# A change to a kernel

A Trainium2 kernel in Tile. Each change is traced through the code before it is run; then its result is given, and at the end why.

## The inputs

From the reference program:

~~~python
D_MODEL = 1024
BATCH = 1
SEQ = 512
DEPTH = 2
N_A_LAYERS = DEPTH // 2
N_B_LAYERS = DEPTH - N_A_LAYERS
N_HEADS = 16
HEAD_DIM = 64
N_KV_GROUPS = 4
HEADS_PER_GROUP = N_HEADS // N_KV_GROUPS
D_FF = 4 * D_MODEL
CONV_WIDTH = 3
CMP_BLOCK = 32
CMP_STRIDE = 16
SEL_BLOCK = 64
SEL_TOP_N = 16
WINDOW = 512
PHI_HIDDEN = 256
N_BUCKETS = 32
MAX_DISTANCE = 128
Q_BLOCK = 128
EPS = 1e-6
NEG_INF = -1e30
FORCED_SCORE = 1e9
kernel_name = "yoco_shortconv_nsa_hybrid"
_drawn_inputs = setup_inputs
def setup_inputs(seed: int = 0) -> dict:
    key = jax.random.key(seed)
    ks = jax.random.split(key, 22)
    f32 = jnp.float32
    D, H, G, dh = D_MODEL, N_HEADS, N_KV_GROUPS, HEAD_DIM
    def nrm(k, shape, scale):
        return jax.random.normal(k, shape, f32) * scale
    return {
        "x": nrm(ks[0], (BATCH, SEQ, D), 1.0),
        "rel_bias": nrm(ks[1], (N_BUCKETS, H), 0.5),
        "norm_mix": 1.0 + nrm(ks[2], (DEPTH, D), 0.1),
        "norm_mlp": 1.0 + nrm(ks[3], (DEPTH, D), 0.1),
        "mlp_w1": nrm(ks[4], (DEPTH, D, D_FF), D ** -0.5),
        "mlp_w2": nrm(ks[5], (DEPTH, D_FF, D), 0.5 * D_FF ** -0.5),
        "a_w_in": nrm(ks[6], (N_A_LAYERS, D, 3 * D), D ** -0.5),
        "a_conv_w": nrm(ks[7], (N_A_LAYERS, CONV_WIDTH, D), CONV_WIDTH ** -0.5),
        "a_w_out": nrm(ks[8], (N_A_LAYERS, D, D), D ** -0.5),
        "kv_norm": 1.0 + nrm(ks[9], (D,), 0.1),
        "w_kv": nrm(ks[10], (D, 6 * G * dh), D ** -0.5),
        "cmp_pe_k": nrm(ks[11], (CMP_BLOCK, dh), 0.1),
        "cmp_pe_v": nrm(ks[12], (CMP_BLOCK, dh), 0.1),
        "phi_k_w1": nrm(ks[13], (CMP_BLOCK * dh, PHI_HIDDEN), (CMP_BLOCK * dh) ** -0.5),
        "phi_k_w2": nrm(ks[14], (PHI_HIDDEN, dh), PHI_HIDDEN ** -0.5),
        "phi_v_w1": nrm(ks[15], (CMP_BLOCK * dh, PHI_HIDDEN), (CMP_BLOCK * dh) ** -0.5),
        "phi_v_w2": nrm(ks[16], (PHI_HIDDEN, dh), PHI_HIDDEN ** -0.5),
        "b_w_qg": nrm(ks[17], (N_B_LAYERS, D, H * dh + 3 * H), D ** -0.5),
        "b_w_o": nrm(ks[18], (N_B_LAYERS, H * dh, D), (H * dh) ** -0.5),
        "final_norm": 1.0 + nrm(ks[19], (D,), 0.1),
    }
def setup_inputs(seed=0):
    import zlib
    import numpy as np
    out = dict(_drawn_inputs(seed))
    spreads = {}
    factors = {'kv_norm': 3.348, 'cmp_pe_k': 8.0, 'cmp_pe_v': 3.63}
    for name, (base, spread) in spreads.items():
        noise = np.random.default_rng([zlib.crc32(name.encode()), seed]).standard_normal(out[name].shape)
        drawn = base * np.exp(spread * noise) if base else spread * noise
        out[name] = __import__('jax').numpy.asarray(drawn.astype(out[name].dtype))
    for name, factor in factors.items():
        out[name] = (out[name] * factor).astype(out[name].dtype)
    return out
~~~

## The kernel

This version passes the check below. Parts that the changes do not touch are left out, as marked.

~~~python
import math
from contextlib import contextmanager, nullcontext, ExitStack
import numpy as np
import concourse.bass as bass
import concourse.tile as tile
from concourse import mybir
from concourse._compat import with_exitstack
F32 = mybir.dt.float32
F16 = mybir.dt.float16
AF = mybir.ActivationFunctionType
OP = mybir.AluOpType
PSUM = bass.MemoryType.PSUM
DRAM = bass.MemoryType.DRAM
S, D, F, H, G, DH = 512, 1024, 4096, 16, 4, 64
# ... lines 15 to 23 left out
SP = 1024.0
# ... lines 25 to 29 left out
EXT = PAD + S
TW = 528
def onehot_buckets():
    dist = np.arange(S).astype(np.int32)
# ... lines 34 to 59 left out
class Plan:
# ... lines 61 to 63 left out
    LOOK = {"PE": 60.0, "DVE": 150.0, "ACT": 150.0, "POOL": 0.0, "SP": 0.0}
    HOP = {"PE": 55.0, "DVE": 36.0, "ACT": 36.0, "POOL": 60.0, "SP": 28.0}
    def __init__(self, nc, tc):
        self.tc, self.active = tc, False
        self.engines = {"PE": nc.tensor, "ACT": nc.scalar, "DVE": nc.vector, "POOL": nc.gpsimd, "SP": nc.sync}
# ... lines 69 to 105 left out
    def hold(self, name, op, args, kwargs):
# ... lines 107 to 113 left out
        t = {"e": name, "op": op, "args": args, "kw": kwargs, "deps": set(), "order": set(), "n": len(self.tasks),
             "ns": self.cost(name, op, args, kwargs, out, ins), "key": len(self.tasks),
             "two": {"DVE": "POOL", "POOL": "DVE"}.get(name) if "dma" not in op and sum(
# ... lines 117 to 148 left out
                if same and (not w or t["e"] == "PE"):
                    t["order"].add(m)
                else:
                    t["deps"].add(m)
        self.tiles[name].append((t["n"], write, box))
    def cost(self, name, op, args, kwargs, out, ins):
        n = max(self.count(a) for a in out + ins)
        if name == "PE":
            n = self.count(out[0])
            if op == "transpose":
                return max(84.0, n / 128 * 109)
# ... lines 160 to 165 stand in the diff
            return 50 + 0.8 * n
        slope, base = self.SLOPE[name], self.BASE[name]
        if op == "tensor_copy" and ins[0].dtype == F16:
            slope *= 0.35
        if out[0].ap[0][1] <= 64 and n > 256:
            base += 110
        elif name == "DVE" and op == "scalar_tensor_tensor" and any(self.count(a) == 1 for a in ins):
            base += 60
        if op == "tensor_tensor" and ins and list(ins[0].ap)[-1][0] == 16:
            slope *= 1.75
        return base + slope * n + (189 if kwargs.get("accum_out") is not None else 0) + (
            20 if op == "tensor_tensor_reduce" else 0)
# ... lines 178 to 184 stand in the diff
        after = [[] for _ in tasks]
        left = []
        for n, shift in self.shifts.pop(0) if self.shifts else ():
            tasks[n]["key"] += shift
        for t in tasks:
            t["order"] -= t["deps"]
            d = t["deps"] | t["order"]
            left.append(len(d))
            for m in d:
                after[m].append(t["n"])
        free = {e: 0.0 for e in self.engines}
        free.update(self.late)
        self.dma = 0.0
# ... lines 198 to 201 left out
        def enter(n):
            t = tasks[n]
            at = max([0.0] + [end[m] + self.HOP[t["e"]] for m in t["deps"]] + [begun[m] for m in t["order"]])
            ready[t["e"]].append((at, t["key"], n))
# ... lines 206 to 209 left out
        while len(order) < len(tasks):
            best = None
            for e, r in ready.items():
                if not r:
                    continue
                r_ = [(max(at, held.get(tasks[n]["two"], 0.0)), key, n, at) for at, key, n in r]
                now = max(free[e], min(r_)[0])
                k = min((key, n, at, was) for at, key, n, was in r_ if at <= now + self.LOOK[e])
# ... lines 218 to 220 left out
            now, key, e, n, at = best
            ready[e].remove((at, key, n))
            t = tasks[n]
            begun[n] = now
            if e == "PE" and now < self.slow:
                t["ns"] *= 2
            free[e] = now + t["ns"]
            if t["two"]:
                held[e] = free[e]
            end[n] = self.land(t, now) if "dma" in t["op"] else now + t["ns"] + self.TAIL[e]
# ... lines 231 to 241 left out
class Slots:
    def __init__(self, pool):
        self.pool, self.kept, self.turn = pool, {}, {}
    def tile(self, shape, dtype, name, bufs=1):
        k = self.turn[name] = self.turn.get(name, -1) + 1
        at = name, k % bufs
        if at not in self.kept:
            self.kept[at] = self.pool.tile(list(shape), dtype, name=f"{name}{at[1]}" if bufs > 1 else name, bufs=1)
        return self.kept[at]
# ... lines 251 to 265 left out
def body(ctx, tc, x, rel_bias, norm_mix, norm_mlp, mlp_w1, mlp_w2, a_w_in, a_conv_w, a_w_out,
# ... lines 267 to 270 left out
    PE, ACT, DVE, POOL, SPQ = (plan.engine(e) for e in ("PE", "ACT", "DVE", "POOL", "SP"))
# ... lines 272 to 279 left out
    def bank(tag, shape=(128, 512)):
        n = {"a": 2, "b": 2, "c": 2, "d": 1, "e": 1}[tag]
        if plan.active:
            at = tag, turns.get(tag, 0) % n
            turns[tag] = at[1] + 1
            if at not in banks:
                banks[at] = psum.tile(list(shape), F32, name=tag, bufs=n)
            return banks[at]
        return psum.tile(list(shape), F32, name=tag, bufs=n)
# ... lines 289 to 292 left out
    def acc():
        turn[0] += 1
        return bank("aabbcc"[turn[0] % 6])
    pieces = []
    def cols(w, c0, n, scale, k0=0, kn=8):
        pieces.append((w[k0 * 128:(k0 + kn) * 128, c0:c0 + n].rearrange("(c p) n -> p c n", p=128),
                       (kn, n), scale))
# ... lines 300 to 323 left out
    def block(w, c0, scale=SW, k0=0, kn=8):
        for k in range(k0, k0 + kn, 4):
            cols(w, c0, 256, scale, k, 4)
# ... lines 327 to 340 left out
    PIECE = 1024
# ... lines 342 to 378 left out
    W_SUMS = ((OP.add, 4, 0, 2), (OP.subtract, 5, 4, 1), (OP.subtract, 6, 1, 0), (OP.subtract, 7, 3, 5))
    R_SUMS = ((OP.subtract, 4, 0, 1), (OP.subtract, 5, 2, 4), (OP.subtract, 6, 2, 0), (OP.subtract, 7, 3, 5))
    PRODUCTS = ((1, 1), (3, 3), (5, 5), (6, 6), (4, 4), (7, 2), (2, 7))
    staged, ready = {}, {}
    pos = {"dma": 0, "cv": 0, "use": 0}
    def blocked(i):
        return pieces[i][1] is None
    def load_piece(first=None):
        i = pos["dma"]
        if i >= len(pieces):
            return
        if i in early or i in made:
            pos["dma"] += 1
            return
        src, shape, sc = pieces[i]
        if shape is None:
            t = wk[0].tile([128, PIECE2], F32, name="wst2", bufs=NS2[0])
            for k, u in enumerate(src):
                if len(u.shape) == 4:
                    for j in range(2):
                        at = k * PIECE + j * 256
                        SPQ.dma_start(t[:, at:at + 256].rearrange("p (j n) -> p j n", j=2), u[:, j])
                else:
                    SPQ.dma_start(t[:, k * PIECE:k * PIECE + 512].rearrange("p (j n) -> p j n", j=2), u)
        else:
# ... lines 404 to 406 left out
            if len(src.shape) == 4:
                v = v.rearrange("p a (j n) -> p a j n", j=2)
                for j in range(2):
                    SPQ.dma_start(v[:, :, j], src[:, :, j])
            elif first:
                for k in (1, 2, 0):
                    (first if k == 1 else SPQ).dma_start(v[:, k], src[:, k])
            else:
                SPQ.dma_start(v, src)
        staged[i] = t
        pos["dma"] += 1
    def convert_piece(step=1024):
# ... lines 419 to 424 left out
        if i in early:
            for name in ("whi", "wlo"):
                u = wpool.tile([128, PIECE], F16, name=name, bufs=NW)
                SPQ.dma_start(u, early_out[i][:, ("whi", "wlo").index(name)])
                ready[i] = ready.get(i, ()) + (u.rearrange("p (a n) -> p a n", a=shape[0]),)
            yield
        elif i in made:
            hl = [wk[0].tile([128, 2, 7, 128], F16, name=n, bufs=NW2) for n in ("whi2", "wlo2")]
            layer, p, h = made[i]
            for n in range(2):
                SPQ.dma_start(hl[n], made_out[layer, p][:, n, 2 * h:2 * h + 2])
            ready[i] = tuple(hl)
            yield
        elif shape is None:
# ... lines 439 to 442 left out
            hi, lo = (wk[0].tile([128, 2, 7, 128], F16, name=n, bufs=NW2) for n in ("whi2", "wlo2"))
            for k in [slice(n, n + 1) for n in range(2)] if plan.active else [slice(0, 2)]:
                ACT.activation(hi[:, k], b[:, k, 1:], AF.Copy, scale=sc)
                DVE.scalar_tensor_tensor(lo[:, k], b[:, k, 1:], sc, hi[:, k], op0=OP.mult, op1=OP.subtract)
            ready[i] = (hi, lo)
            yield
        else:
            a, n = shape
            hi = wpool.tile([128, PIECE], F16, name="whi", bufs=NW)
            lo = wpool.tile([128, PIECE], F16, name="wlo", bufs=NW)
            for s in (256, 512, 0) if i == 0 else range(0, a * n, step):
                e = s + 256 if i == 0 else min(s + step, a * n)
                w = t[:, s:e]
                ACT.activation(hi[:, s:e], w, AF.Copy, scale=sc)
                DVE.scalar_tensor_tensor(lo[:, s:e], w, sc, hi[:, s:e], op0=OP.mult, op1=OP.subtract)
# ... lines 458 to 460 left out
        while pos["dma"] < len(pieces):
            like = [j for j in range(pos["cv"], pos["dma"]) if blocked(j) == blocked(pos["dma"]) and j not in early and j not in made]
            if len(like) >= (NS2[0] if blocked(pos["dma"]) else NS):
                break
            load_piece()
    def split_some(n):
        for i in [i for _, i in zip(range(n), (i for i in early if i not in early_out))]:
            src, (a, k), sc = pieces[i]
            t = wk[0].tile([128, PIECE], F32, name="pre_in", bufs=2)
            SPQ.dma_start(t.rearrange("p (a n) -> p a n", a=a), src)
            both = wk[0].tile([128, 2, PIECE], F16, name="pre_hl", bufs=2)
            ACT.activation(both[:, 0], t, AF.Copy, scale=sc)
            DVE.scalar_tensor_tensor(both[:, 1], t, sc, both[:, 0], op0=OP.mult, op1=OP.subtract)
            early_out[i] = dram.tile([128, 2, PIECE], F16, name=f"early{i}")
            SPQ.dma_start(early_out[i], both)
    def make_seven(layer, p, raw_of, sum_of, out_of):
        v = mlp_w1[layer].rearrange("(c k p) (j m n) -> c p k j m n", k=2, p=128, j=2, n=128)
        kept = made_out[layer, p] = dram.tile([128, 2, 4, 7, 128], F16, name=f"made{layer}{p}")
        for c in range(4):
            raw_, sum_ = raw_of(), sum_of()
            b = raw_.rearrange("p (b n) -> p b n", n=128), sum_.rearrange("p (b n) -> p b n", n=128)
            for k in range(2):
                SPQ.dma_start(b[0][:, 2 * k:2 * k + 2], v[c, :, k, :, 8 + p, :])
# ... lines 484 to 488 left out
            hl = out_of()
            for src, at in ((b[0][:, 1:4], slice(0, 3)), (b[1], slice(3, 7))):
                ACT.activation(hl[:, 0, at], src, AF.Copy, scale=SW)
                DVE.scalar_tensor_tensor(hl[:, 1, at], src, SW, hl[:, 0, at], op0=OP.mult, op1=OP.subtract)
            SPQ.dma_start(kept[:, :, c], hl)
# ... lines 494 to 517 left out
    idle = wk[0].tile([128, S], F16, name="idle")
    DVE.memset(idle, 0.0)
    def keep_busy(n):
        for _ in range(n):
            PE.matmul(bank("c"), idle[:, 0:128], idle, start=True, stop=True)
# ... lines 523 to 526 left out
    ACT.activation(warm, ones, AF.Exp)
    ident = const.tile([128, 128], F32, name="ident")
    ACT.dma_start(ident, ident_c)
# ... lines 530 to 535 left out
    def load_x(c0, c1):
        hs = slice(c0 * 128, c1 * 128)
        SPQ.dma_start(xt4[:, :, hs], x4[:, :, hs])
    load_x(0, 1)
    load_piece(SPQ)
# ... lines 541 to 549 left out
    onehot = wk[0].tile([32, S], F16, name="onehot")
# ... lines 551 to 556 left out
    X = const.tile([128, 8, S], F32, name="X")
    vec = const.tile([128, 64], F32, name="vec")
    pv = bank("e")
    PE.transpose(pv[:, 0:16], mix_in, ident[0:16, 0:16])
    ACT.activation(vec[:, 0:16], pv[:, 0:16], AF.Copy, scale=SX)
    def more_vectors():
        pv = bank("e")
        PE.transpose(pv[:, 0:48], vec_in, ident[0:48, 0:48])
        ACT.activation(vec[:, 16:40], pv[:, 0:24], AF.Copy, scale=SX)
        ACT.activation(vec[:, 40:64], pv[:, 24:48], AF.Copy)
    gain = {"mix0": 0, "mix1": 8, "mlp0": 16, "mlp1": 24, "kv": 32}
    def new_split(p, name, bufs=1):
        t = p.tile([128, 2, 8, S], F16, name=name, bufs=bufs)
        return t[:, 0], t[:, 1]
    def split_gain(dst, c, src, gname):
        g = vec[:, gain[gname] + c:gain[gname] + c + 1]
        hi = ACT.activation(dst[0][:, c], src, AF.Copy, scale=g)
        lo = DVE.scalar_tensor_tensor(dst[1][:, c], src, g, dst[0][:, c], op0=OP.mult, op1=OP.subtract)
# ... lines 575 to 583 left out
    def broadcast_rows(r, tag="e"):
        p = bank(tag)
        for t in range(4):
            PE.transpose(p[:, t * 128:(t + 1) * 128], r[:, t:t + 1].to_broadcast([128, 128]), ident)
        return p
    def row_tile(p, scale):
        t = work.tile([128, S], F32, name="rb", bufs=3)
        ACT.activation(t, p, AF.Copy, scale=scale)
        return t
    class SumSq:
        def __init__(self):
            self.acc = work.tile([128, S], F32, name="ssacc", bufs=1)
            self.n = 0
        def add(self, src):
            if self.n == 0:
                ACT.activation(self.acc, src, AF.Square)
            else:
                q = work.tile([128, S], F32, name="sq", bufs=1)
# ... lines 602 to 604 left out
        def rstd(self):
            p = bank("d")
# ... lines 607 to 609 left out
    def mm3(ps, w, xs, start, stop):
        PE.matmul(ps, w[0], xs[0], start=start, stop=False)
        PE.matmul(ps, w[0], xs[1], start=False, stop=False)
        PE.matmul(ps, w[1], xs[0], start=False, stop=stop)
    def pair(xs, ps, kn=8, mid={}):
        for c in range(kn):
# ... lines 616 to 621 left out
            for m in range(2):
                mm3(ps[m], [u[:, c % 4, m * 128:(m + 1) * 128] for u in w], [u[:, c] for u in xs],
                    c == 0, c == kn - 1)
    def ftile(name, bufs=2, n=S):
        return wk[0].tile([128, n], F32, name=name, bufs=bufs)
    def split_to(hi, lo, src, scale=1.0):
        ACT.activation(hi, src, AF.Copy, scale=scale)
        if scale == 1.0:
            DVE.tensor_tensor(lo, src, hi, op=OP.subtract)
        else:
            DVE.scalar_tensor_tensor(lo, src, scale, hi, op0=OP.mult, op1=OP.subtract)
    xs = new_split(wk[0], "x0")
    first_hi, first_lo = [], [None]
    def x_chunk(c):
        p = bank("de"[c % 2])
        for t in range(4):
            last = PE.transpose(p[:, t * 128:(t + 1) * 128], xt[t][:, c * 128:(c + 1) * 128], ident)
# ... lines 639 to 654 left out
    def block_sums(c, gname, z, dst):
        for k in range(2):
            g = vec[:, gain[gname] + 2 * c + k:gain[gname] + 2 * c + k + 1]
            ACT.activation(z[:, 2 * k:2 * k + 2].rearrange("p a n -> p (a n)"), X[:, 2 * c + k], AF.Copy, scale=g)
        for e, o, a, b in R_SUMS:
            DVE.tensor_tensor(z[:, o], z[:, a], z[:, b], op=e)
        ACT.activation(dst[0], z[:, 4:8], AF.Copy)
        DVE.tensor_tensor(dst[1], z[:, 4:8], dst[0], op=OP.subtract)
    def seven(xs, sums, names, dlo, dhi=None):
        X_, W_, V_ = (bank(g)[:, 0:256] for g in "abc")
        ws = [next_piece(), next_piece()]
        cv = ahead()
        def block_of(hl, c, b):
            if b < 4:
                return xs[hl][:, 2 * c + b // 2, (b % 2) * 256:(b % 2) * 256 + 256]
            return sums[hl][:, 4 * c + b - 4]
        def product(i, ps, more=False):
            a, b = PRODUCTS[i]
            for c in range(4):
                wh, wl = (u[:, c % 2, a - 1] for u in ws[c // 2])
                xh, xl = (block_of(hl, c, b) for hl in range(2))
                PE.matmul(ps, wh, xh, start=c == 0 and not more, stop=False, skip_group_check=more)
                PE.matmul(ps, wl, xh, start=False, stop=False, skip_group_check=more)
                PE.matmul(ps, wh, xl, start=False, stop=c == 3, skip_group_check=more)
        u2, u5 = (wk[0].tile([128, 256], F32, name=n, bufs=1) for n in names)
        product(0, X_)
        ACT.activation(W_, X_, AF.Copy)
        product(4, V_)
        ACT.activation(u5, V_, AF.Copy)
        next(cv, None)
        product(2, W_, True)
        ACT.activation(u2, W_, AF.Copy)
# ... lines 687 to 692 left out
        if dhi is not None:
            ACT.activation(dhi[:, 1], X_, AF.Copy)
        drain(cv)
        product(6, W_, True)
        if dhi is not None:
            ACT.activation(dhi[:, 0], W_, AF.Copy)
        return dlo, W_, X_
    sums = work.tile([128, 2, 16, 256], F16, name="xs")
    ys = None
    for p in range(4):
        pc, pu, pb = [], [], []
        if p == 0:
# ... lines 705 to 738 left out
            rb2 = ftile("rb2", 1)
            DVE.tensor_tensor(rb2, rby, rby, op=OP.mult)
            ws = [next_piece(), next_piece()]
            ys = new_split(wk[0], "xt")
        if p == 1:
            ext = wk[0].tile([H, EXT], F32, name="ext")
            POOL.memset(ext[:, 0:PAD], NEG)
            pe_ = bank("e")
            parts_of = wk[0].tile([32, 3, H], F16, name="relb3")
            for k in range(3):
                with plan.behind(first_lo[0]):
                    ACT.activation(parts_of[:, k], relb, AF.Copy)
                if k < 2:
                    DVE.tensor_tensor(relb, relb, parts_of[:, k], op=OP.subtract)
            for k in range(3):
                PE.matmul(pe_[0:H, :], parts_of[:, k], onehot, start=k == 0, stop=k == 2)
            ACT.activation(ext[:, PAD:], pe_[0:H, :], AF.Copy, scale=SL)
# ... lines 756 to 758 left out
            pp = bank("d")
            for i in range(2):
                PE.transpose(pp[:, i * 16:(i + 1) * 16], pe_in[:, i], ident[0:16, 0:16])
            ACT.activation(pet.rearrange("p a b -> p (a b)"), pp[:, 0:32], AF.Copy)
        for part, dst in ((1, pc), (2, pu), (0, pb)):
            if (p, part) in SEVEN:
                d = wk[0].tile([128, 2, S], F32, name="sv_d", bufs=2)
                seven(xs, [sums[:, hl] for hl in range(2)], ("sv_u", "sv_p"), d[:, :, 0:256], d[:, :, 256:512])
# ... lines 767 to 775 left out
            for c in SUM_AT.get((p, part), ()):
                z = wk[0].tile([128, 8, 256], F32, name="sv_z", bufs=1)
                with plan.behind(first_lo[0]):
                    block_sums(c, "mix0", z, [sums[:, hl, 4 * c:4 * c + 4] for hl in range(2)])
            for m in range(2):
                ch = 2 * p + m
                if dst is pc:
                    if m == 0:
                        tmps = []
                    t = ftile("cv_t", 2)
                    DVE.scalar_tensor_tensor(t, pc[m], 1.0 / (SY * SY), rb2, op0=OP.mult, op1=OP.mult)
                    tmps.append(t)
                elif dst is pu:
                    if m == 0:
                        convs = []
                    v = ftile("cv_v", 2, S + 2)
                    DVE.memset(v[:, 0:2], 0.0)
                    DVE.tensor_tensor(v[:, 2:], pu[m], tmps[m], op=OP.mult)
                    cw = [vec[:, 40 + 8 * k + ch:41 + 8 * k + ch] for k in range(3)]
                    o = ftile("cv_o", 2)
                    ACT.activation(o, v[:, 0:S], AF.Copy, scale=cw[0])
                    for k in (1, 2):
                        DVE.scalar_tensor_tensor(o, v[:, k:k + S], cw[k], o, op0=OP.mult, op1=OP.add)
                    convs.append(o)
                else:
                    b = ftile("cv_b", 2)
                    DVE.tensor_tensor(b, pb[m], rby, op=OP.mult)
                    DVE.tensor_tensor(b, b, convs[m], op=OP.mult)
                    split_to(ys[0][:, ch], ys[1][:, ch], b)
    def residual_in(ps, ch, scale):
        DVE.scalar_tensor_tensor(X[:, ch], ps, scale, X[:, ch], op0=OP.mult, op1=OP.add)
# ... lines 807 to 825 left out
    def mlp_up(xs, ss, rh, half, rb, gname, kept):
        turn[0], layer = 1, int(gname[-1])
        first = half == 0
        if not first:
            sums = [u[:, 5:8].rearrange("p a b n -> p (a b) n")[:, 0:16] for u in rh]
            for hl in range(2):
                POOL.dma_start(sums[hl], kept[:, hl])
# ... lines 833 to 836 left out
        def squares(p):
            ph = held[p]
            t = wk[0].tile([128, 2, S], F32, name="ml_t", bufs=1)
            if len(ph) == 3:
                lo, hi = slice(0, 256), slice(256, 512)
                DVE.scalar_tensor_tensor(t[:, :, lo], ph[0], 0.0, rb[:, None, lo].to_broadcast([128, 2, 256]),
                                         op0=OP.max, op1=OP.mult)
                for m in range(2):
                    DVE.scalar_tensor_tensor(t[:, m, hi], ph[1 + m], 0.0, rb[:, hi], op0=OP.max, op1=OP.mult)
            else:
                for m in range(2):
                    DVE.scalar_tensor_tensor(t[:, m], ph[m], 0.0, rb, op0=OP.max, op1=OP.mult)
# ... lines 849 to 852 left out
            ACT.activation(rh[0][:, p], z[:, 1:8], AF.Copy)
            DVE.tensor_tensor(rh[1][:, p], z[:, 1:8], rh[0][:, p], op=OP.subtract)
        held = {}
        for p in range(8):
# ... lines 857 to 867 left out
            if first and p in SUMS_AT:
# ... lines 869 to 871 left out
                for hl in range(2):
                    SPQ.dma_start(kept[:, hl, 4 * c:4 * c + 4], rh[hl][:, 7, 0:4])
        return rb
    copied = [None]
    def combine(p, acc7, done):
# ... lines 877 to 881 left out
        def stt(o, ps, y):
            DVE.scalar_tensor_tensor(o, ps, sc, y, op0=OP.mult, op1=OP.add)
        p1 = wk[0].tile([128, 256], F32, name="dn_p", bufs=1)
        copied[0] = ACT.activation(p1, P1, AF.Copy, scale=sc)
# ... lines 886 to 901 left out
    def mlp_down(rh, done, mid=None, last=None):
        post = iter(())
        for p in range(4):
            bk = [bank(g) for g in ("aabb" if p % 2 == 0 else "ccde")]
# ... lines 906 to 945 left out
    def first_half(hp, xs, ss, gname):
        kept = dram.tile([128, 2, 16, 256], F16, name="kept_" + gname)
        rh = tuple(hp.tile([128, 8, 7, 256], F16, name=n) for n in ("rh", "rl"))
        rb = mlp_up(xs, ss, rh, 0, None, gname, kept)
        mlp_down(rh, None)
        begin_plan(DVE=3500.0, ACT=1000.0)
# ... lines 952 to 967 left out
    with pool("attn") as ap_:
        wk[0] = ap = Slots(ap_)
        begin_plan(DVE=5600.0, ACT=4500.0)
        xq = new_split(ap, "xq")
        KD = ap.tile([128, 2, 2, G, S], F16, name="KD")
        VT = ap.tile([128, 4, 2, 512], F16, name="VT")
        GT = ap.tile([128, 4, 48], F32, name="GT")
        KC = ap.tile([128, 2, G, 32], F16, name="KC")
        VC = ap.tile([128, 2, G, 4, 64], F16, name="VC")
# ... lines 977 to 995 left out
        load_T(0)
        copy_Tc(0)
        rbk = rbq = rtok = None
        def rows_after_first():
            nonlocal rbk, rbq, rtok
            r = ss.r
            pr = broadcast_rows(r)
            rbk = row_tile(pr, RD * SK / (SW * SX))
            rbq = row_tile(pr, RD * SQ / 8.0 / (SW * SX))
            rtok = ap.tile([128, 2, 4], F32, name="rtok")
# ... lines 1006 to 1012 stand in the diff
        def abank():
            return acc() if lead_in[0] else bank("a")
        def gated_pair(xs, mid=None):
            po = [abank(), abank()]
            for half in range(2):
                w = next_piece()
                cv = ahead_fine()
                for c in range(4):
                    if mid and (half, c) == (1, 1):
                        mid()
# ... lines 1023 to 1033 left out
        def keys(br):
# ... lines 1035 to 1037 left out
            for m in range(2):
                t = scaled(po[m], rbk)
                for s in range(2):
                    g, r = 2 * m + s, slice(64 * s, 64 * s + 64)
                    o = slice(64 - 64 * s, 128 - 64 * s)
                    ACT.activation(KD[r, br, 0, g], t[r], AF.Copy)
                    DVE.tensor_tensor(KD[r, br, 1, g], t[r], KD[r, br, 0, g], op=OP.subtract)
                    SPQ.dma_start(KD[o, br, :, g], KD[r, br, :, g])
# ... lines 1046 to 1049 left out
        def values(br):
# ... lines 1051 to 1053 left out
            ps = [b0[:, 0:256], b0[:, 256:512], b1[:, 0:256], b1[:, 256:512]]
            for t in range(4):
                for c in range(8):
                    lx = [u[:, c, t * 128:(t + 1) * 128] for u in xkv]
                    w = ws[c // 4]
                    PE.matmul(ps[t], lx[0], w[0][:, c % 4], start=c == 0, stop=False)
                    PE.matmul(ps[t], lx[0], w[1][:, c % 4], start=False, stop=False)
                    PE.matmul(ps[t], lx[1], w[0][:, c % 4], start=False, stop=c == 7)
# ... lines 1062 to 1064 left out
            for t in range(4):
                hi = VT[:, t, 0, br * 256:br * 256 + 256]
                lo = VT[:, t, 1, br * 256:br * 256 + 256]
                ACT.activation(hi, ps[t], AF.Copy, scale=rtok[:, 0, t:t + 1])
                DVE.scalar_tensor_tensor(lo, ps[t], rtok[:, 0, t:t + 1], hi, op0=OP.mult, op1=OP.subtract)
            yield
        def gates():
# ... lines 1072 to 1081 left out
            for t in range(4):
                ACT.activation(GT[:, t], pg[:, t * 48:(t + 1) * 48], AF.Tanh, bias=zero, scale=rtok[:, 1, t:t + 1])
            DVE.tensor_scalar(GT, GT, 1.0, 0.5 * SO / (SP * SV), op0=OP.add, op1=OP.mult)
            gc = GT[:, 0].rearrange("p (h b) -> p h b", b=3)[:, :, 0]
            DVE.tensor_scalar(gc, gc, any_, None, op0=OP.mult)
            yield
        def queries(g):
            po = yield from gated_pair(xq)
            q = ap.tile([128, 4, S], F16, name="Q", bufs=4)
            for m in range(2):
                t = scaled(po[m], rbq)
                for s in range(2):
                    h, r = 2 * m + s, slice(64 * s, 64 * s + 64)
                    o = slice(64 - 64 * s, 128 - 64 * s)
                    ACT.activation(q[r, h], t[r], AF.Copy)
                    for a in (slice(0, 256), slice(256, S)) if g else (slice(0, S),):
                        (POOL if g else DVE).tensor_tensor(q[o, h, a], t[r, a], q[r, h, a], op=OP.subtract)
                yield
            Qs[g] = q
        def raw(which):
            po = yield from gated_pair(xkv)
            both = (ap.tile if which == 0 else work.tile)([128, 2, 8, S], F16, name="xs" if which else "big", bufs=1)
            kr = [both[:, hl] for hl in range(2)]
            DVE.memset(both[:, :, 4], 0.0)
            for half in range(2):
                at = slice(half, S, 64)
# ... lines 1108 to 1114 stand in the diff
                hl = whole[:, 2 * m:2 * m + 2]
                split_to(hl[:, 0], hl[:, 1], t)
                for s in range(2):
                    g, r = 2 * m + s, slice(64 * s, 64 * s + 64)
                    SPQ.dma_start(both[0:64, :, g, 0:S - 32], hl[r, :, 0:S - 32])
                    SPQ.dma_start(both[64:128, :, g, 0:S - 32], hl[r, :, 32:S])
                yield
            KRs[which] = kr
        KRs = {}
        def phi(which):
            kr = KRs[which]
            ph = [bank("a"), bank("a")]
            for quarter in range(4):
                w = next_piece()
                cv = ahead_fine()
                for c in range(4):
                    cc = 4 * quarter + c
                    at = 64 * (cc % 8) + cc // 8
                    rhs = [u[:, 0:5, at:at + 31] for u in kr]
# ... lines 1134 to 1139 left out
            hs = ap.tile([128, 2, 2, G, 32], F16, name="phi_h", bufs=1)
            DVE.memset(hs[:, :, :, :, 31:32], 0.0)
            for m in range(2):
                bias = ap.tile([128, 2], F32, name="phi_b", bufs=2)
                ACT.activation(bias[:, 0:1], ph[m][:, 124:125], AF.Copy)
                ACT.activation(bias[:, 1:2], ph[m][:, 124:125], AF.Copy, scale=0.5 / (SW * SK))
                t = ap.tile([128, G, 31], F32, name="phi_t", bufs=2)
                v = ph[m][:, 0:124].rearrange("p (g j) -> p g j", g=4)
                ACT.activation(t, v, AF.Tanh, bias=bias[:, 1:2], scale=0.5 / (SW * SK))
                ACT.activation(t, t, AF.Identity, bias=ones)
                DVE.scalar_tensor_tensor(t, v, bias[:, 0:1], t, op0=OP.add, op1=OP.mult)
# ... lines 1151 to 1154 left out
            if which == 0:
                pk = bank("e")
                w2 = [ap.tile([128, 2, 2, 64], F16, name=f"phi_w2{i}") for i in range(2)]
# ... lines 1158 to 1165 left out
            else:
                pv = bank("e")
                hd = ap.tile([128, 4, S], F16, name="kr_hl", bufs=1).rearrange(
                    "p (m i) (g h n) -> p m i g h n", m=2, g=G, h=4)
                for m in range(2):
                    for i in range(2):
                        DVE.tensor_copy(hd[:, m, i], hs[:, m, i][:, :, None, :].to_broadcast([128, G, 4, 32]))
                for g in range(4):
                    o = pv[:, g * 64:(g + 1) * 64]
                    for m in range(2):
                        lh = [hd[:, m, i, g].rearrange("p h n -> p (h n)") for i in range(2)]
                        PE.matmul(o, lh[0], w[0][:, m], start=m == 0, stop=False)
# ... lines 1178 to 1184 stand in the diff
                yield
            drain(ahead())
        done = set()
        oT = {}
        xm = None
        def out_proj(g, early=0):
            ws, pos_ = [], []
            def products(p, chunks, cv=iter(())):
                for c in chunks:
                    for m in range(2):
                        mm3(pos_[p][m], [u[:, c, m * 128:(m + 1) * 128] for u in ws[p]],
# ... lines 1196 to 1219 left out
        def wide_weights(p):
            halves = lambda: ap.tile([128, 4, S], F16, name="kr_hl", bufs=1).rearrange(
                "p a n -> p (a n)")[:, 0:1792].rearrange("p (i b n) -> p i b n", i=2, n=128)
            for _ in make_seven(1, p, lambda: work.tile([128, S], F32, name="ssacc", bufs=1),
                                lambda: work.tile([128, S], F32, name="sq", bufs=1), halves):
# ... lines 1225 to 1233 left out
        def add_parts(g, n, qb, src, scale):
            if (g // 2, qb) not in og:
                og[g // 2, qb] = ap.tile([128, 2, 256], F32, name="o", bufs=6)
            dst = og[g // 2, qb][:, g % 2:g % 2 + n].rearrange("p g (h d) -> p (g h) d", d=64)
            nb, nh = src.shape[1], src.shape[2]
            was = [parts.get((g + i, qb), 0) for i in range(n)]
            assert n == 1 or len({w > 0 for w in was}) == 1
            for i in range(n):
                parts[g + i, qb] = was[i] + 1
            flat = lambda u: u.rearrange("p b h d -> p (b h) d")
            sc = scale[:, :, None].to_broadcast([128, nb * nh, 64])
# ... lines 1245 to 1251 stand in the diff
                POOL.tensor_tensor(dst, t[:, 0], t[:, 1], op=OP.add)
            else:
                for b in range(nb):
                    POOL.tensor_tensor(dst, dst, t[:, b], op=OP.add)
        def finish(g, n, qb):
            nonlocal ot
            if ot is None:
                o16 = ap.tile([128, 2, 8, S], F16, name="big", bufs=1)
                ot = (o16[:, 0], o16[:, 1])
            p = bank("c")
            for j in range(n):
                for i in range(2):
                    PE.transpose(p[:, (2 * j + i) * 128:(2 * j + i + 1) * 128],
                                 og[g // 2, qb][:, (g + j) % 2, i * 128:(i + 1) * 128], ident)
# ... lines 1266 to 1275 left out
        class Full:
            def __init__(self, g, qb, br, heads):
                self.g, self.qb, self.br, self.heads = g, qb, br, heads
                self.nb = qb + 1
                self.nk = 128 * self.nb
                self.w = self.nk * len(heads)
            def need(self, s):
                if s == 0:
                    return [f"q{self.g}"] + ["k1"] * self.br
                return {3: [f"v{self.br}", "gates"]}.get(s, [])
            def st0(self):
                g, qb, br, nk = self.g, self.qb, self.br, self.nk
                if (self.g, self.qb) not in keep:
                    keep[self.g, self.qb] = [None, ap.tile([128, 8], F32, name="l", bufs=8)]
                l = keep[self.g, self.qb][1]
                s = bank("b")
                for j, h in enumerate(self.heads):
                    q = Qs[g][:, h, qb * 128:(qb + 1) * 128]
# ... lines 1294 to 1318 stand in the diff
                if k[0] is None or (alone(g) and self.heads[0] == 0):
                    outs[0] += 1
                    k[0] = bank("d")
                vc = slice(br * 256 + g * 64, br * 256 + g * 64 + 64)
                for j, h in enumerate(self.heads):
                    o = k[0][:, (br * 4 + h) * 64:(br * 4 + h) * 64 + 64]
                    for b in range(self.nb):
                        at = j * self.nk + b * 128
                        ph, pl = (u[:, at:at + 128] for u in self.pt)
                        PE.matmul(o, ph, VT[:, b, 0, vc], start=b == 0, stop=False)
                        PE.matmul(o, ph, VT[:, b, 1, vc], start=False, stop=False)
                        PE.matmul(o, pl, VT[:, b, 0, vc], start=False, stop=b == self.nb - 1)
                if self.heads[-1] == 3 and alone(g):
# ... lines 1332 to 1334 left out
                    DVE.tensor_tensor(rl, rl, gt, op=OP.mult)
                    add_parts(g, 1, qb, k[0].rearrange("p (b h d) -> p b h d", b=2, d=64)[:, br:br + 1], rl)
                    self.last = parts[g, qb] == goal(g)
                elif self.heads[-1] == 3 and br == 1:
# ... lines 1339 to 1342 left out
                    DVE.tensor_tensor(by, by, gt, op=OP.mult)
# ... lines 1344 to 1350 left out
        class Cmp:
            def __init__(self, gp, qb):
                self.gp, self.qb = gp, qb
                self.n = 8 * qb + 8
            def need(self, s):
                return [f"q{2 * self.gp}", f"q{2 * self.gp + 1}", "phi0", "cmp"] if s == 0 else []
            def st0(self):
                gp, qb, n = self.gp, self.qb, self.n
                if (gp, qb) == (0, 3):
                    done.add("cmp0")
                s = bank("b")[:, 0:256].rearrange("p (h n) -> p h n", h=8)
                for j in range(8):
                    g, h = 2 * gp + j // 4, j % 4
# ... lines 1364 to 1370 stand in the diff
                self.biased = DVE.tensor_tensor(lg[:, :, :n], s[:, :, :n], tv, op=OP.add)
                mx = ap.tile([128, 8], F32, name="c_m", bufs=2)
                DVE.tensor_reduce(mx, lg[:, :, :n], axis=mybir.AxisListType.X, op=OP.max)
                DVE.tensor_tensor(lg[:, :, :n], lg[:, :, :n], mx[:, :, None].to_broadcast([128, 8, n]),
                                  op=OP.subtract)
                self.p = ftile("at_p", 3)[:, 0:256].rearrange("p (h n) -> p h n", h=8)
                if n < 32:
                    POOL.memset(self.p[:, :, n:], 0.0)
                ACT.activation(self.p[:, :, :n], lg[:, :, :n], AF.Exp, bias=zero, scale=1.0 / SL)
                self.l = ap.tile([128, 8], F32, name="c_l", bufs=4)
                DVE.tensor_reduce(self.l, self.p[:, :, :n], axis=mybir.AxisListType.X, op=OP.add)
            def st1(self):
                pt = bank("c")
# ... lines 1384 to 1390 stand in the diff
                DVE.scalar_tensor_tensor(self.pt[1], self.ps, SP, self.pt[0], op0=OP.mult, op1=OP.subtract)
            def st3(self):
                gp, qb = self.gp, self.qb
                po = bank("e")
                for j in range(2):
                    ph, pl = (u[:, j * 128:(j + 1) * 128] for u in self.pt)
                    vc = [VC[:, i, 2 * gp + j].rearrange("p h d -> p (h d)") for i in range(2)]
                    o = po[:, j * 256:(j + 1) * 256]
                    PE.matmul(o, ph, vc[0], start=True, stop=False)
                    PE.matmul(o, ph, vc[1], start=False, stop=False)
                    PE.matmul(o, pl, vc[0], start=False, stop=True)
# ... lines 1402 to 1404 left out
                DVE.tensor_tensor(rl, rl, gt, op=OP.mult)
# ... lines 1406 to 1433 left out
        for at, gp, qb in CMPS:
            items.insert(at, Cmp(gp, qb))
# ... lines 1436 to 1445 left out
            for name, cost, until in AGENDA:
                rate = cost / (until - was)
                was = until
                for u in work_of[name]():
                    yield ("wait" if u == "wait" else (u or 0.1) / rate)
                done.add(name)
        bg = units()
        fills = (u for p in MADE7[1] for u in wide_weights(p))
        def need(item, s):
            for k in item.need(s):
# ... lines 1456 to 1462 stand in the diff
                need(items[i], 0)
                items[i].st0()
                with plan.behind(items[i].biased):
                    at_item.get(i, lambda: None)()
                if i in copy_at:
                    copy_Tc(copy_at[i])
            if i >= FILL_AT:
                for _ in range(FILL):
                    next(fills, None)
            credit += 1.0
            while credit > 0.0:
                u = next(bg, "end")
                if u in ("wait", "end"):
                    credit = 0.0
                else:
                    credit -= u
            for s in (2, 1, 3, 4):
                j = i - lead[s]
                if 0 <= j < len(items):
                    need(items[j], s)
                    getattr(items[j], f"st{s}")()
        for _ in bg:
            pass
        drain(fills)
        lead_in[0] = True
        xm = new_split(work, "xs")
        ss2 = SumSq()
        drain(out_proj(2, 2))
        plan.issue()
    xs = xm
    ss = ss2
    with pool("hidden_b") as hp:
# ... lines 1495 to 1498 left out
        fng = [work.tile([128, S], F32, name="rb", bufs=3) for _ in range(2)]
        for half in range(2):
            POOL.dma_start(fng[half], bass.AP(tensor=final_norm.tensor, offset=final_norm.offset + half * S,
                                                   ap=[[0, 128], [1, S]]))
            ACT.activation(fng[half], fng[half], AF.Copy, scale=math.sqrt(D))
# ... lines 1504 to 1507 left out
        ACT.activation(turner, ident, AF.Copy, scale=1.0 / sc)
        gT = hp.tile([128, 256], F32, name="gT")
        ACT.activation(gT, fng[1][:, 256:512], AF.Copy, scale=sc)
        def gains(p, n=2):
            return fng[p // 2][:, (p % 2) * 256:(p % 2) * 256 + n * 128]
        def square(v, t, k, scale=1.0):
            junk = hp.tile([128, 2, S], F32, name="ml_t", bufs=1)[:, 0, 0:v.shape[1]]
            ACT.activation(junk, v, AF.Square, scale=scale, accum_out=ssf[:, t, k:k + 1])
        def turn_tokens(ps, t, tiles):
            for m, ch in enumerate(tiles):
                PE.transpose(ps[:, m * 128:(m + 1) * 128], X[:, ch, t * 128:(t + 1) * 128], ident)
        def token_major(p, h, tag):
            ps = bank(tag)
            for i in range(2):
                turn_tokens(ps[:, i * 256:(i + 1) * 256], 2 * h + i, (2 * p, 2 * p + 1))
            for i in range(2):
                t = 2 * h + i
                v, o = ps[:, i * 256:(i + 1) * 256], xt[t][:, p * 256:(p + 1) * 256]
                square(v, t, p)
                last = ACT.activation(o, v, AF.Copy)
                POOL.tensor_tensor(o, o, gains(p), op=OP.mult)
# ... lines 1529 to 1533 left out
        def put(t, queue, at=slice(0, D)):
            queue.dma_start(out[0, t * 128:(t + 1) * 128, at], xt[t][:, at])
        def last_b(acc7, ws, product):
# ... lines 1537 to 1543 left out
            def stt(o, ps, y):
                DVE.scalar_tensor_tensor(o, ps, sc, y, op0=OP.mult, op1=OP.add)
# ... lines 1546 to 1560 left out
            def close(t):
# ... lines 1562 to 1564 left out
                if t == 3:
                    ACT.activation(xt[t][:, lo], xt[t][:, lo], AF.Copy, scale=c)
                    put(t, ACT, lo)
                rest = hi if t == 3 else early
                DVE.scalar_tensor_tensor(xt[t][:, 768:1024], v, c, gT, op0=OP.mult, op1=OP.mult)
                DVE.tensor_scalar(xt[t][:, rest], xt[t][:, rest], c, None, op0=OP.mult)
                put(t, SPQ, slice(512, 1024) if t == 3 else slice(0, D))
            p1 = hp.tile([128, 256], F32, name="dn_p", bufs=1)
            wv = hp.tile([128, 2, 256], F32, name="dn_w", bufs=1)
            tk = {t: bank("b") for t in (2, 3)}
            product(0)
            ACT.activation(p1, P1, AF.Copy, scale=sc)
# ... lines 1577 to 1590 left out
            ps = [bank("a") for t in range(2)]
            for t in range(2):
                turn_tokens(ps[t], t, (6, 7))
            for t in range(2):
                square(ps[t][:, 0:256], t, 4)
# ... lines 1596 to 1599 left out
            for t in range(2):
                DVE.scalar_tensor_tensor(xt[t][:, 768:1024], ps[t][:, 0:256], r[:, t:t + 1], gains(3),
                                         op0=OP.mult, op1=OP.mult)
                DVE.tensor_scalar(xt[t][:, early], xt[t][:, early], r[:, t:t + 1], None, op0=OP.mult)
                put(t, SPQ)
# ... lines 1605 to 1634 left out
~~~

## The check

Each version is built for the chip and then run in the instruction-level simulator with its race detector on. The run must end, and the outputs must be finite and agree with the reference within bounds. A version can fail by a data race, a semaphore race, a deadlock, NaN or inf, wrong values, a read of memory that it has not written, or a refusal by the build. The simulator fills memory that was never written with NaN and refuses most reads of bytes that still belong to an earlier tile. Tile gives a tile its slot at its first write; tiles of one tag take their slots in the order in which the code first writes them, while other ready work may be reordered; a deadlock over slots is found when the kernel is built.

## Change 1, to the kernel above

~~~diff
--- before.py
+++ after.py
@@ -160,6 +160,8 @@
             if ins[0].dtype == F32:
                 return 223.0 if n == 1 else n * 1.7
             return max(25.3, n * 0.4213)
+        if "transpose" in op:
+            return 24.0 * n / 16
         if "dma" in op:
             return 370.0 if ins[0].space == DRAM else 640.0
         if op == "memset":
@@ -178,7 +180,7 @@
     def land(self, t, at):
         ap = t["args"][0]
         b = self.count(ap) * ap.ap[0][1] * (2 if ap.dtype == F16 else 4)
-        self.dma = max(at + 3600, self.dma) + b / 325.0
+        self.dma = max(at + (t["ns"] + 2400 if "transpose" in t["op"] else 3600), self.dma) + b / 325.0
         return self.dma
     def issue(self):
         tasks = self.tasks
@@ -1006,7 +1008,7 @@
             DVE.tensor_scalar(rtok[:, 0], r, RD * SV / (SW * SX), None, op0=OP.mult)
             DVE.tensor_scalar(rtok[:, 1], r, RD * 0.5 / (SW * SX), None, op0=OP.mult)
         def scaled(ps, rb):
-            t = ftile("at_s", 3)
+            t = ftile("at_s", 2)
             DVE.tensor_tensor(t, ps, rb, op=OP.mult)
             return t
         lead_in = [True]
@@ -1108,7 +1110,7 @@
                 split_to(kr[0][:, 4, at], kr[1][:, 4, at], pet[:, which, 8 * half:8 * half + 8], SK)
             whole = ap.tile([128, 4, S], F16, name="kr_hl", bufs=1)
             for m in range(2):
-                t = ftile("at_s", 3)
+                t = ftile("at_s", 2)
                 by_stride = lambda a: a.rearrange("p (b r) -> p r b", r=16)
                 DVE.tensor_tensor(t.rearrange("p (r b) -> p r b", r=16), by_stride(po[m]), by_stride(rbk),
                                   op=OP.mult)
@@ -1178,7 +1180,7 @@
                         PE.matmul(o, lh[0], w[1][:, m], start=False, stop=False)
                         PE.matmul(o, lh[1], w[0][:, m], start=False, stop=m == 1)
                 for g in range(4):
-                    t = ftile("at_s", 3)[:, 0:256].rearrange("p (h d) -> p h d", h=4)
+                    t = ftile("at_s", 2)[:, 0:256].rearrange("p (h d) -> p h d", h=4)
                     DVE.tensor_tensor(t, pv[:, None, g * 64:(g + 1) * 64].to_broadcast([128, 4, 64]),
                                       hmask[:, :, None].to_broadcast([128, 4, 64]), op=OP.mult)
                     split_to(VC[:, 0, g], VC[:, 1, g], t)
@@ -1245,7 +1247,7 @@
             if not was[0] and nb == 1:
                 DVE.tensor_tensor(dst, flat(src), sc, op=OP.mult)
                 return
-            t = ap.tile([128, 512], F32, name="o_t", bufs=1)[:, 0:nb * nh * 64].rearrange(
+            t = ftile("at_s", 2)[:, 0:nb * nh * 64].rearrange(
                 "p (b h d) -> p b h d", b=nb, d=64)
             DVE.tensor_tensor(flat(t), flat(src), sc, op=OP.mult)
             if not was[0]:
@@ -1294,25 +1296,26 @@
                     o = s[:, j * nk:(j + 1) * nk]
                     PE.matmul(o, q, KD[:, br, 0, g, :nk], start=True, stop=False)
                     PE.matmul(o, q, KD[:, br, 1, g, :nk], start=False, stop=True)
-                lg = ftile("at_s", 3)
-                mn = ap.tile([128, 4], F32, name="at_m", bufs=3)
-                self.p = ftile("at_p", 3)
+                lg = self.p = ftile("at_p", 3)
+                mn = ap.tile([128, 4], F32, name="at_m", bufs=4)
                 lo = 128 * qb + PAD
                 for j, h in enumerate(self.heads):
                     w = slice(j * nk, (j + 1) * nk)
                     self.biased = DVE.tensor_tensor_reduce(lg[:, w], s[:, w], TG[g][:, h, lo:lo - nk:-1],
                                                            -1.0 / SL, 3e38, OP.add, OP.min, mn[:, j:j + 1])
-                    ACT.activation(self.p[:, w], lg[:, w], AF.Exp, bias=mn[:, j:j + 1], scale=-1.0,
+                    ACT.activation(lg[:, w], lg[:, w], AF.Exp, bias=mn[:, j:j + 1], scale=-1.0,
                                    accum_out=l[:, br * 4 + h:br * 4 + h + 1])
             def st1(self):
-                pt = bank("c")
-                for b in range(self.w // 128):
-                    PE.transpose(pt[:, b * 128:(b + 1) * 128], self.p[:, b * 128:(b + 1) * 128], ident)
-                self.pt = [ap.tile([128, S], F16, name=n, bufs=3)[:, :self.w] for n in ("at_ph", "at_pl")]
-                self.ps = pt[:, :self.w]
-                ACT.activation(self.pt[0], self.ps, AF.Copy, scale=SP)
+                n = self.w
+                self.hl = ap.tile([128, 2 * S], F16, name="at_hl", bufs=2)[:, :2 * n]
+                ACT.activation(self.hl[:, :n], self.p[:, :n], AF.Copy, scale=SP)
             def st2(self):
-                DVE.scalar_tensor_tensor(self.pt[1], self.ps, SP, self.pt[0], op0=OP.mult, op1=OP.subtract)
+                n = self.w
+                DVE.scalar_tensor_tensor(self.hl[:, n:], self.p[:, :n], SP, self.hl[:, :n], op0=OP.mult,
+                                         op1=OP.subtract)
+                pt = ap.tile([128, 2 * S], F16, name="at_pt", bufs=3)
+                SPQ.dma_start_transpose(pt[:, :2 * n].rearrange("p (b q) -> p b q", q=128), self.hl)
+                self.pt = [pt[:, :n], pt[:, n:2 * n]]
             def st3(self):
                 g, qb, br = self.g, self.qb, self.br
                 k = keep[self.g, self.qb]
@@ -1364,7 +1367,7 @@
                     q = Qs[g][:, h, qb * 128:(qb + 1) * 128]
                     PE.matmul(s[:, j, :n], q, KC[:, 0, g, :n], start=True, stop=False)
                     PE.matmul(s[:, j, :n], q, KC[:, 1, g, :n], start=False, stop=True)
-                lg = ftile("at_s", 3)[:, 0:256].rearrange("p (h n) -> p h n", h=8)
+                lg = ftile("at_s", 2)[:, 0:256].rearrange("p (h n) -> p h n", h=8)
                 i = 8 * qb + 7
                 tc_ = TC[gp].rearrange("p g h n -> p (g h) n")
                 tv = tc_[:, :, i::-1] if i - n < 0 else tc_[:, :, i:i - n:-1]
@@ -1384,7 +1387,8 @@
                 for j in range(2):
                     PE.transpose(pt[:, j * 128:(j + 1) * 128],
                                  self.p[:, 4 * j:4 * j + 4].rearrange("p h n -> p (h n)"), ident)
-                self.pt = [ap.tile([128, S], F16, name=n, bufs=3)[:, 0:256] for n in ("at_ph", "at_pl")]
+                pt = ap.tile([128, 2 * S], F16, name="at_pt", bufs=3)
+                self.pt = [pt[:, 0:256], pt[:, S:S + 256]]
                 self.ps = pt[:, 0:256]
                 ACT.activation(self.pt[0], self.ps, AF.Copy, scale=SP)
             def st2(self):
@@ -1456,7 +1460,7 @@
                 while k not in done:
                     if next(bg, "end") in ("wait", "end"):
                         raise RuntimeError(k)
-        lead = {1: 2, 2: 3, 3: 4, 4: 6}
+        lead = {1: 1, 2: 2, 3: 4, 4: 6}
         credit = 0.0
         for i in range(len(items) + 6):
             if i < len(items):
~~~

### Trace

1. Hunks in order.
 - `cost`: a `transpose` branch; model only.
 - `land`: a different latency for a transposing DMA; model only.
 - `scaled`, `raw`, `phi`, Cmp `lg`: tag `at_s` goes from 3 to 2 slots.
 - `add_parts`: `o_t` goes, and `t` becomes an `at_s` tile.
 - Full.st0: `lg` and `self.p` become one `at_p` tile; `at_m` goes from 3 to 4 slots.
 - Full.st1/st2: no PE transpose and no bank "c". ACT and DVE write fp16 halves into `at_hl` (2 slots), and an SP DMA transpose fills `at_pt` (3 slots).
 - Cmp.st1: `at_ph`/`at_pl` become two parts of an `at_pt` tile.
 - `lead`: st1 goes from 2 to 1, st2 from 3 to 2.

2. Model hunks. The "PE" branch returns before the new line, so only a DMA reaches it. For n = 1024 it gives 24*1024/16 = 1536 ns. Only the chosen order changes; the planner still adds `deps` from recorded accesses. Nothing fails here.

3. Space per partition.
 - Removed: one `at_s` (2048 B), `o_t` (2048 B), and three each of `at_ph` and `at_pl` (6*1024 = 6144 B), in all 10240 B.
 - Added: `at_hl` 2*2*512*2 = 4096 B and `at_pt` 3*2048 = 6144 B, in all 10240 B.
 - `at_m` gains one 16 B tile plus padding.
 Growth is negligible, and the full total cannot be formed from what is printed.

4. `at_s` with two slots. Is a holder still needed two allocations later? In `add_parts`, `t` is written by DVE and read by POOL in the same call. Its size nb*nh*64 must be at most 512, as it was in `o_t`. In `scaled`, the generator can yield only after the readers of `t` have been traced. In Cmp.st0, `lg` is used up by the Exp before st0 ends. Every read precedes the next reuse in code order, and the planner records that order. This closes.

5. Full.st0 in place: `tensor_tensor_reduce` writes `lg[:, w]`, then ACT reads and writes the same slice with Exp. The elementwise reader and writer coincide, and `st1` reads `self.p` afterwards. With scale -1 and bias the row minimum `mn`, each row of each head has one element exp(0) = 1. `at_p` has three slots. Item j writes at step j and is last read in st2 at step j+2; the slot returns at step j+3. Sound.

6. Full.st1/st2 operands. `hl` is [128, 2n] fp16, and the destination view is [128, b, 128] in SBUF. The Trainium skill's DMA page asks for an HWDGE issuer, a 2-byte dtype, an SBUF destination and a partition count that is a multiple of 16. SP, fp16, SBUF and 128 satisfy these. Block b receives hl columns 128b to 128b+127 transposed, so `pt[:, :n]` holds the high halves and `pt[:, n:2*n]` the low halves, in the layout st3 uses. All printed transposes go through SP, so there is no second transposing stream in the printed lines. `at_hl` is written at j+1 and finished at j+2, where st2 comes before the next st1 (`for s in (2, 1, 3, 4)`). Two slots are enough.

7. Cmp.st1, the new name. The first line is `pt = bank("c")`, and the PE transposes write `pt[:, j*128:(j+1)*128]` into that bank. Then comes `pt = ap.tile([128, 2 * S], F16, name="at_pt", bufs=3)`, which rebinds `pt`. The unchanged next lines are `self.ps = pt[:, 0:256]` and `ACT.activation(self.pt[0], self.ps, AF.Copy, scale=SP)`. Does `self.ps` still mean the bank? The context lines follow one another with nothing between, so no. `self.ps` is `at_pt[:, 0:256]`, exactly the bytes of `self.pt[0]`. The transposed compressed probabilities in bank "c" are never read by these lines.

8. What the ACT then reads. `Slots.tile` returns a kept tile with `turn % 3`, so the bytes are those of the slot's last user. If no user came before, this tile has not written them: a refused read. If a Full item came before, they hold its transposed high halves, since w is 384 or 512 in full rows for likely head groups, and any w >= 256 covers columns 0:256. The list of items and `CMPS` are left out, so the first Cmp's index is unseen. It does need `phi0`, `cmp`, `q0` and `q1`, while a Full with branch 0 asks only for one `q` at st0, and Cmps are inserted by `items.insert(at, ...)`. A place after three Full items is therefore likely, though not shown.

9. Values in the stale case. A Full high half is fp16(p*1024), with p = 1 present in every row and head, so entries near 1024 occur. For qb = 0 with four heads, columns 0:256 are heads 0 and 1 entire, each with such maxima. The activation multiplies by `SP = 1024.0` again: 1024*1024 = 1048576, above the fp16 maximum of 65504, so inf is stored. Any p above about 1/16 overflows.

10. Cmp.st2 then computes `self.ps`*SP minus `self.pt[0]` with both naming the same inf bytes: inf - inf = NaN into `self.pt[1]`. Cmp.st3 multiplies both by VC in PE into bank "e". The NaN reaches `add_parts` and so the attention output.

11. Slot count of `at_pt`. Full allocates at step j+2 in st2, Cmp at j+1 in st1, and both are read in st3 at j+4. At step j+1 for a Cmp j among Fulls, st2 of item j-1 takes a slot, then st1 of Cmp j takes the next, and only then does st3 of item j-3 run. Tiles j-3, j-2, j-1 and j are four live tiles in three slots, so Cmp j gets j-3's tile. Its write precedes j-3's read in code, and the kept tile has no release to delay it. Item j-3 then multiplies corrupted `self.pt`. This is a second fault, certain for such a neighbourhood, and it also confirms that step 9's stale contents are a Full's high halves.

12. `lead` otherwise: `need(items[j], s)` still runs before each stage, and st3 keeps 4, so V and gates timing is unchanged.

13. Weighing. The shadowed `pt` is certain on every schedule, and the slot overlap adds damage. Whether it shows as a read of unwritten bytes (a Cmp among the first three users) or as inf and then NaN (a Cmp after Full items) depends on the unseen `CMPS`. The needs of a Cmp make the later place more probable. The forecast is failure, with inf in the fp16 probabilities met first and an unwritten read as the alternative.

Verdict before the run: it produces NaN or inf (chance of passing: 3 in 100).

### Result

The version produced NaN or inf.

~~~text
NonfiniteError: the PE array's copy of I-7795's weights has 475 nonfinite elements, 2.899169921875%
~~~

## Trying a fix

Steps 7 to 11 found it. The count 475 is 2.899169921875% of 16384, one 128 x 128 stationary block, the shape of `ph` or `pl`. Taking the `at_pt` tile in `Cmp.st2`, with `self.ps` bound to the bank first, cures steps 7 and 11 within three slots.

~~~diff
--- before.py
+++ after.py
@@ -1388,9 +1388,9 @@
                     PE.transpose(pt[:, j * 128:(j + 1) * 128],
                                  self.p[:, 4 * j:4 * j + 4].rearrange("p h n -> p (h n)"), ident)
+                self.ps = pt[:, 0:256]
+            def st2(self):
                 pt = ap.tile([128, 2 * S], F16, name="at_pt", bufs=3)
                 self.pt = [pt[:, 0:256], pt[:, S:S + 256]]
-                self.ps = pt[:, 0:256]
                 ACT.activation(self.pt[0], self.ps, AF.Copy, scale=SP)
-            def st2(self):
                 DVE.scalar_tensor_tensor(self.pt[1], self.ps, SP, self.pt[0], op0=OP.mult, op1=OP.subtract)
             def st3(self):
~~~

`self.ps` names bank "c" again, so the ACT and DVE read transposed probabilities. Every item now takes its `at_pt` tile in st2 and reads it in st3 two steps later, so at most three are live. No space is added, and the bank lives no longer than the DVE read already required. The remaining risk is a fault hidden so far: another user of bank "c" in left-out lines, or the DMA transpose's order or layout. A pass is likely. Chance of passing: 85 in 100.

The patched version passed the check.

The run confirms that the patched version passes the check; it was not run on a chip. The patch cures both faults: `self.ps` names the bank again, and each item takes its `at_pt` slot in st2. Neither cure was run without the other. It gives up only the earlier place of the Cmp's ACT copy, which now stands in st2, one step later; the DMA transposes and the new leads stay.

## Why change 1 failed

The rule comes from the code: a view belongs to the tile that its name denotes when it is taken, and a rotating tag needs a slot for each tile still to be read. Before the change, `pt` stayed the bank, and both kinds of item took their tiles in st1, two steps before st3, so three slots sufficed. A chip would be harmed too: the printed lines read the wrong bytes there as well.

The trace in hindsight. The forecast of failure was right. Step 7 decided it; steps 9 and 10 gave the arithmetic, which holds on recounting. Steps 8, 9 and 13 rested on the unprinted item order and head groups. The result fits their stale case: nonfinite weights, not a refused read of unwritten bytes.

Step 11's second fault is real in the printed order when a Cmp follows three items of either kind. The patched version lacks it, because a Cmp now takes its slot one step later, after st3 of item j-3 has read; its separate effect was not run. The message does not tell whose block it names: in that order `st3` of item j-3 reads the overwritten tile before the Cmp's own `st3` does.

To carry over. When a change merges tiles under a new local name, follow every unchanged later use of that name to the object it now denotes. When stages allocate from one rotating tag at different distances, count the live tiles in the order in which the stages are called.
